# A change to a kernel

A Trainium2 kernel in Tile. Each change is traced through the code before it is run; then its result is given, and at the end why.

## The inputs

From the reference program:

~~~python
D_MODEL = 1024
BATCH = 1
SEQ = 2048
DEPTH = 1
CHUNK = 64
D_MIX = D_MODEL
D_SSM = D_MIX // 2
D_ATT = D_MIX - D_SSM
SSM_GROUP = 16
N_SSM_GROUPS = D_SSM // SSM_GROUP
SSM_STATE = 64
HEAD_DIM = 64
N_HEADS = D_ATT // HEAD_DIM
LEFT_CHUNKS = 8
BAND = (LEFT_CHUNKS + 1) * CHUNK
MAX_REL = 128
D_FF = -(-8 * D_MODEL // (3 * 256)) * 256
D_IN = D_SSM + 3 * D_ATT
EPS = 1e-6
DT_MIN = 1e-3
DT_MAX = 1e-1
kernel_name = "hymba_s5_chunked_attention_block"
_drawn_inputs = setup_inputs
def setup_inputs(seed: int = 0) -> dict:
    key = jax.random.key(seed)
    ks = jax.random.split(key, 24)
    f32 = jnp.float32
    L, G, P, H = DEPTH, N_SSM_GROUPS, SSM_STATE, SSM_GROUP
    def nrm(k, shape, scale):
        return jax.random.normal(k, shape, f32) * scale
    def gain(k, n):
        return 1.0 + 0.05 * jax.random.normal(k, (L, n), f32)
    lam_re = -0.5 + 0.01 * jax.random.normal(ks[3], (L, G, P), f32)
    lam_im = math.pi * jnp.arange(P, dtype=f32)[None, None, :] + 0.01 * jax.random.normal(ks[4], (L, G, P), f32)
    log_dt = jax.random.uniform(ks[5], (L, G), f32, math.log(DT_MIN), math.log(DT_MAX))
    return {
        "x": jax.random.normal(ks[0], (BATCH, SEQ, D_MODEL), f32),
        "norm_mix_g": gain(ks[1], D_MODEL),
        "w_in": nrm(ks[2], (L, D_MODEL, D_IN), D_MODEL ** -0.5),
        "ssm_lam_re": lam_re,
        "ssm_lam_im": lam_im,
        "ssm_log_dt": log_dt,
        "ssm_b_re": nrm(ks[6], (L, G, P, H), (2.0 * H) ** -0.5),
        "ssm_b_im": nrm(ks[7], (L, G, P, H), (2.0 * H) ** -0.5),
        "ssm_c_re": nrm(ks[8], (L, G, H, P), (2.0 * P) ** -0.5),
        "ssm_c_im": nrm(ks[9], (L, G, H, P), (2.0 * P) ** -0.5),
        "ssm_d": nrm(ks[10], (L, G, H), 1.0),
        "ssm_w_glu": nrm(ks[11], (L, D_SSM, D_SSM), D_SSM ** -0.5),
        "ssm_b_glu": nrm(ks[12], (L, D_SSM), 0.02),
        "attn_rel_bias": nrm(ks[13], (L, N_HEADS, 2 * MAX_REL + 1), 0.5),
        "norm_ssm_out_g": gain(ks[14], D_SSM),
        "norm_att_out_g": gain(ks[15], D_ATT),
        "w_out": nrm(ks[16], (L, D_MIX, D_MODEL), D_MIX ** -0.5),
        "norm_ffn_g": gain(ks[17], D_MODEL),
        "w_gate": nrm(ks[18], (L, D_MODEL, D_FF), D_MODEL ** -0.5),
        "w_up": nrm(ks[19], (L, D_MODEL, D_FF), D_MODEL ** -0.5),
        "w_down": nrm(ks[20], (L, D_FF, D_MODEL), D_FF ** -0.5),
        "norm_final_g": 1.0 + 0.05 * jax.random.normal(ks[21], (D_MODEL,), f32),
    }
def setup_inputs(seed=0):
    import zlib
    import numpy as np
    out = dict(_drawn_inputs(seed))
    spreads = {}
    factors = {'ssm_lam_re': 200.0,
     'ssm_b_glu': 8.0,
     'ssm_lam_im': 35.184,
     'ssm_log_dt': 40.232,
     'ssm_b_re': 49.168,
     'ssm_b_im': 49.328,
     'ssm_c_re': 49.432,
     'ssm_c_im': 49.312}
    for name, (base, spread) in spreads.items():
        noise = np.random.default_rng([zlib.crc32(name.encode()), seed]).standard_normal(out[name].shape)
        drawn = base * np.exp(spread * noise) if base else spread * noise
        out[name] = __import__('jax').numpy.asarray(drawn.astype(out[name].dtype))
    for name, factor in factors.items():
        out[name] = (out[name] * factor).astype(out[name].dtype)
    return out
~~~

## The kernel

This version passes the check below. Parts that the changes do not touch are left out, as marked.

~~~python
import math
from contextlib import ExitStack
from itertools import chain, cycle, islice
import concourse.bass as bass
import concourse.tile as tile
from concourse import mybir
from concourse.masks import make_identity
F32 = mybir.dt.float32
F32R = mybir.dt.float32r
I32 = mybir.dt.int32
AF = mybir.ActivationFunctionType
ALU = mybir.AluOpType
AX = mybir.AxisListType
P = 128
SEQ, D = 2048, 1024
KT = D // P
DS = 512
NG, CH, NS = 32, 16, 64
NPR = NG // 2
L = 8
NC = SEQ // L
GB, GP = 4, 2
H, HD = 8, 64
SB = 512
NSB = SEQ // SB
FF = 2816
NF = FF // P
HALF = 1024
EPS = 1e-6
LAG = 2
WB = 3
OPEN, GSTART = 119, 122
R1 = 13
SGB = 2
ON_POOL = 2, 5, 7
RA1, RA2 = 2, 12
QS = 4, 5, 6, 7, 0, 1, 2, 3
HTA = -12, -9
HTS = -8, -6
HTP = 2
LIGHT = 0.8
SL = 1
LPH = 2
V0 = 0, 4
DB, XB = 3, 2
SW = 15
CUT = -8, -2, 2, 7, 13, 19, 24
CUTL = -8, -2, 2, 7, 13, 19, 23
ORDER = "sptf"
PINA = True
YL = 8
YX = 9
X1B = 6
TAIL = (0, 512), (512, 256), (768, 256)
MAGIC = 12582912.0
F2 = NF // 2
SB_, CB_, GB_ = 5, 5, 10
DG = 3
DGROUPS = (3, 3, 3, 2), (3, 3, 3)
LATER = 230
TAILF = 9, 10, 20, 21
class Ordered:
    def __init__(self, tc):
        self.tc = tc
    def matmul(self, *a, **b):
        return self.tc.keep_in_program_order(self.tc.nc.tensor.matmul(*a, **b))
    def transpose(self, *a, **b):
        return self.tc.keep_in_program_order(self.tc.nc.tensor.transpose(*a, **b))
class Pinned:
    def __init__(self, tc, eng):
        self.tc, self.eng = tc, eng
    def __getattr__(self, name):
        f = getattr(self.eng, name)
        return lambda *a, **b: self.tc.keep_in_program_order(f(*a, **b))
class K:
    def __init__(self, tc, io):
        self.tc, self.nc, self.io = tc, tc.nc, io
        self.n = 0
        self.te = Ordered(tc)
        self.ta = self.te if PINA else tc.nc.tensor
        self.V, self.A, self.Q = (Pinned(tc, e) for e in (tc.nc.vector, tc.nc.scalar, tc.nc.sync))
    def pk(self):
        return self.tc.alloc_tile_pool(name="pk", bufs=1, side="right", reuse_waits="tile")
    def t(self, pool, tag, shape, dt=F32, **kw):
        self.n += 1
        return pool.tile(list(shape), dt, tag=tag, name=f"{tag}_{self.n}", **kw)
def f32(ap):
    return ap.bitcast(F32)
def newton(k, pool, ps, n, w, V=None):
    V = V or k.nc.vector
# ... lines 91 to 101 left out
def tok_sums(k, te, ps, c, sq):
    for i in range(4):
        te.matmul(ps[:, c + i : c + i + 1], sq[:, i * P : (i + 1) * P], k.ones[:], start=True, stop=True)
def spread(k, te, pb, o, c):
    for i in range(4):
        te.transpose(pb[:, i * P : (i + 1) * P], o[:, c + i : c + i + 1].to_broadcast([P, P]), k.ident[:])
def rstd_steps(k, te, psum, pool, tag, sq, n, out, then=None, **kw):
    nt = out.shape[-1] // P
    ps = k.t(psum, *tag, **kw)
    sqs = sq if isinstance(sq, list) else [sq]
    for i in range(nt):
        for m, sq in enumerate(sqs):
            te.matmul(ps[:, i : i + 1], sq[:, i * P : (i + 1) * P], k.ones[:], start=m == 0, stop=m == len(sqs) - 1)
    with k.tc.high_priority():
        o = newton(k, pool, ps[:, :nt], n, nt)
    yield
    pb = k.t(then or psum, *tag, **kw)
    for i in range(nt):
        te.transpose(pb[:, i * P : (i + 1) * P], o[:, i : i + 1].to_broadcast([P, P]), k.ident[:])
    k.nc.scalar.copy(out, pb[:, : nt * P])
    yield
def mm3(te, out, whi, wlo, xhi, xlo, first, last, **kw):
    te.matmul(out, whi, xhi, start=first, stop=False, **kw)
    te.matmul(out, whi, xlo, start=False, stop=False, **kw)
    te.matmul(out, wlo, xhi, start=False, stop=last, **kw)
def split(k, hi, lo, raw, lo_eng=None, hi_eng=None):
    nc = k.nc
    (hi_eng or nc.scalar).copy(hi, raw)
    (lo_eng or nc.gpsimd).tensor_tensor(lo, raw, f32(hi), op=ALU.subtract)
def ssm_prologue(k, ident, S):
    tc, nc, io = k.tc, k.nc, k.io
    V = nc.vector
    with tc.tile_pool(name="pro", bufs=1) as p:
        lr, li, ld = (k.t(p, n, [P, NPR]) for n in ("lr", "li", "ld"))
        nc.gpsimd.dma_start(lr[:], io["lam_re"])
        nc.gpsimd.dma_start(li[:], io["lam_im"])
        nc.gpsimd.dma_start(ld[:], io["log_dt"])
        br, bi, cr, ci = (k.t(p, n, [P, NPR, CH]) for n in ("br", "bi", "cr", "ci"))
        nc.gpsimd.dma_start(br[:], io["b_re"])
        nc.gpsimd.dma_start(bi[:], io["b_im"])
        nc.gpsimd.dma_start(cr[:], io["c_re"])
        nc.gpsimd.dma_start(ci[:], io["c_im"])
        ddt = k.t(p, "ddt", [CH, NG])
        nc.gpsimd.dma_start(ddt[:], io["ssm_d"])
        yield
        V.tensor_scalar(ci[:], ci[:], -1.0, None, op0=ALU.mult)
        cnt = [0]
        def sm(dt=F32):
            cnt[0] += 1
            return k.t(p, f"s{cnt[0]}", [P, NPR], dt)
        def ts(in0, s1, s2=None, op0=ALU.mult, op1=ALU.add):
            o = sm()
            if s2 is None:
                V.tensor_scalar(o[:], in0[:], s1, None, op0=op0)
            else:
                V.tensor_scalar(o[:], in0[:], s1, s2, op0=op0, op1=op1)
            return o
        def tt(a, b, op):
            o = sm()
            V.tensor_tensor(o[:], a[:], b[:], op=op)
            return o
        def stt(a, s, b, op0, op1):
            o = sm()
            V.scalar_tensor_tensor(o[:], a[:], s, b[:], op0=op0, op1=op1)
            return o
        def rnd(a, s):
            m = ts(a, s, MAGIC, ALU.mult, ALU.add)
            return ts(m, MAGIC, None, ALU.subtract)
        def poly(r, cs):
            o = ts(r, cs[0], cs[1])
            for c in cs[2:]:
                o = tt(o, r, ALU.mult)
                o = ts(o, c, None, ALU.add)
            return o
        def pow2(kk):
            f = ts(kk, 127.0, 8388608.0, ALU.add, ALU.mult)
            i = sm(I32)
            V.tensor_copy(i[:], f[:])
            return i
# ... lines 181 to 228 left out
        fi = tt(tt(tt(ai, lr, ALU.mult), tt(a1, li, ALU.mult), ALU.subtract), rden, ALU.mult)
        def cmul(our, oui, xr, xi, yr, yi, shape, neg=False, eng=V, tag="cm"):
            n = math.prod(shape)
            w = 576 if eng is V else 64
            ops = (ALU.add, ALU.subtract) if neg else (ALU.subtract, ALU.add)
            def v(m):
                a = k.t(p, tag + m, [P, w])[:, :n]
                if len(shape) == 3:
                    return a.rearrange("p (a b c) -> p a b c", a=shape[0], b=shape[1])
                return a.rearrange("p (a b) -> p a b", a=shape[0])
            for out, op, y1, y2 in ((our, ops[0], yr, yi), (oui, ops[1], yi, yr)):
                t1, t2 = v("1"), v("2")
                eng.tensor_tensor(t1, xr, y1, op=ALU.mult)
                eng.tensor_tensor(t2, xi, y2, op=ALU.mult)
                eng.tensor_tensor(out, t1, t2, op=op)
        def transposes(pk, b_, wt):
            bst = k.t(pk, "bst", [P, 8, 2, NS], bufs=2)
            for q in range(4):
                ps = k.t(k.pro_psum, "pp", [P, 512])[:].rearrange("p (a b) -> p a b", a=4)
                for c in range(2):
                    k.te.transpose(ps[:, c, :], wt[c][:, q].rearrange("p j c -> p (j c)"), ident[:])
                nc.scalar.copy(bst[:, 2 * q : 2 * q + 2].rearrange("p g c n -> p c g n"), ps[:, :2].rearrange("p c (g n) -> p c g n", g=2))
                if q % 2:
                    yield
            nc.gpsimd.dma_start(S["bst"][b_], bst[:].rearrange("p g c n -> p (g c n)"))
        bbr, bbi = k.t(p, "bbr", [P, NPR, CH]), k.t(p, "bbi", [P, NPR, CH])
        def bc(a, n):
            return a.unsqueeze(2).to_broadcast([P, NPR, n])
# ... lines 257 to 262 left out
        def extend(tr, ti, base, n, **kw):
            def b(a):
                return a[:, :, base : base + 1].to_broadcast([P, NPR, n])
            o = 1 if tr.shape[2] == 9 else 0
            cmul(tr[:, :, base + 1 : base + 1 + n], ti[:, :, base + 1 : base + 1 + n],
                 tr[:, :, o : o + n], ti[:, :, o : o + n], b(tr), b(ti), [NPR, n], **kw)
# ... lines 269 to 271 left out
        def pc(a, qs, n):
            return a[:, qs, :n].unsqueeze(3).to_broadcast([P, 4, n, CH])
        def rc(a, qs):
            return a[:, qs, L - 1 :: -1].unsqueeze(3).to_broadcast([P, 4, L, CH])
        def cc(a, qs, n):
            return a[:, qs].unsqueeze(2).to_broadcast([P, 4, n, CH])
        for g2 in range(2):
            for c, bt in ((0, bbr), (1, bbi)):
                nc.gpsimd.dma_start(S["bb"][:, g2, c].rearrange("q n m -> n q m"), bt[g2 * NS : (g2 + 1) * NS])
        yield
        def products(out, n, xr, xi, yr, yi, neg):
            ops = (ALU.add, ALU.subtract) if neg else (ALU.subtract, ALU.add)
            t1, t2 = (k.t(p, m, [P, 576])[:, : 64 * n].rearrange("p (a b c) -> p a b c", a=4, b=n) for m in ("cm1", "cm2"))
            for o, op, y1, y2 in ((out[0], ops[0], yr, yi), (out[1], ops[1], yi, yr)):
                k.V.tensor_tensor(t1, xr, y1, op=ALU.mult)
                yield
                k.V.tensor_tensor(t2, xi, y2, op=ALU.mult)
                yield
                k.V.tensor_tensor(o, t1, t2, op=op)
                yield
        def pair(n):
            ts = [k.t(p, f"vw{i}", [P, 576], bufs=4)[:, : 64 * n] for i in range(2)]
            return ts, [t.rearrange("p (a b c) -> p a b c", a=4, b=n) for t in ts]
        for b_ in range(4):
# ... lines 296 to 298 left out
            for g2 in range(2):
                for c in range(2):
                    nc.gpsimd.dma_start(S["v"][qs, g2, c].rearrange("q n m -> n q m"),
                                      vt[c][g2 * NS : (g2 + 1) * NS].rearrange("n q k c -> n q (k c)"))
        wts = []
# ... lines 304 to 308 left out
        a8 = S["a8"]
        G, kw = nc.gpsimd, dict(eng=nc.gpsimd, tag="cp")
        G.tensor_copy(a8[:, 0, :, 0:1], pr[:, :, 8:9])
        G.tensor_copy(a8[:, 1, :, 0:1], pi[:, :, 8:9])
# ... lines 313 to 321 left out
        kt = k.t(pk, "kt", [CH, 8, P], bufs=5)
        nc.gpsimd.memset(kt[:], 0.0)
        for b_ in range(4):
            nc.gpsimd.dma_start(S["kt"][:, 8 * b_ : 8 * b_ + 8, 0], kt[:])
        bb = k.t(pk, "bbg", [P, NG, CH])
        nc.sync.dma_start(bb[:], S["bb"].rearrange("q g c n m -> (c n) (q g) m"))
# ... lines 328 to 335 left out
        for b_ in range(4):
# ... lines 337 to 345 left out
            V.tensor_tensor(kt[:, :, :CH], kt[:, :, :CH], dm[:, gs], op=ALU.add)
            nc.gpsimd.dma_start(S["kt"][:, gs, 1], kt[:])
        for b_ in range(4):
            yield from transposes(pk, b_, wts[b_])
        pk.release()
RING = "hi0x", "lo0x", "hi1x", "lo1x", "hi2x", "lo2x", "xt", "xt"
def u_phase(k, ident, S, aw, front):
    tc, nc, io = k.tc, k.nc, k.io
    with ExitStack() as cx:
        po = cx.enter_context(tc.tile_pool(name="uo", side="right", bufs=1, reuse_waits="tile"))
        p1 = cx.enter_context(tc.tile_pool(name="u1", side="right", bufs=1, reuse_waits="tile"))
        psum = cx.enter_context(tc.tile_pool(name="ups", bufs=6, space=bass.MemoryType.PSUM, reuse_waits="tile"))
        psum2 = cx.enter_context(tc.tile_pool(name="ups2", bufs=2, space=bass.MemoryType.PSUM, reuse_waits="tile"))
# ... lines 359 to 361 left out
        te, V, A, Q = k.te, k.V, k.A, k.Q
        X, ST, pbs = {}, {}, {}
        def ring(q):
            return k.t(aw, RING[q], [P, SB], bufs=2 if q > 5 else 1)
        def pair(b, q):
            pool, x = (po, "o") if b % 2 else (aw, "")
            return tuple(k.t(pool, f"{n}{q}{x}", [P, 512], F32R) for n in ("hi", "lo"))
        def load(b):
            xts = [ring(q) for q in range(KT)]
            for q, xt in enumerate(xts):
                Q.dma_start(xt[:], io["xp"][q * P : (q + 1) * P, 2 * b : 2 * b + 2, :].rearrange("p j c -> p (j c)"))
            return xts
        def operands(b, xts, work=0, each=None):
            X[b] = []
            for q, xt in enumerate(xts):
                hi, lo = pair(b, q)
                A.copy(hi[:], xt[:])
                V.tensor_tensor(lo[:], xt[:], f32(hi[:]), op=ALU.subtract)
                X[b].append((hi, lo))
                do(work)
                if each:
                    each(q)
# ... lines 384 to 399 left out
        def squares(b):
            ST[b] = ss = k.t(p1, "ss", [P, 4], bufs=4)
            for i in range(2):
                xn = k.t(aw, "w", [P, 2, D], bufs=WB)
                Q.dma_start(xn[:], io["x"].rearrange("(h p j) d -> j h p d", p=P, j=L)[2 * b + i].rearrange("h p d -> p h d"))
                for h in range(2):
                    A.activation(xn[:, h], xn[:, h], AF.Square, accum_out=ss[:, 2 * i + h : 2 * i + h + 1])
        def mm(b, f, ps, q):
            fs = slice(f * P, (f + 1) * P)
            mm3(te, ps[:], wh[:, q, fs], wl[:, q, fs], X[b][q][0][:], X[b][q][1][:], q == 0, q == KT - 1)
        def sums(b):
            ST[b] = newton(k, p1, ST[b][:], D, 4, V)
        def spread_(b):
            ps = k.t(psum2, "pp", [P, 512])
            spread(k, te, ps, ST[b], 0)
            pbs[b] = pb = k.t(p1, "pb", [P, 512], bufs=3)
            A.copy(pb[:], ps[:])
            A.copy(rsn[:, 2 * b : 2 * b + 2, :], pb[:].rearrange("p (j c) -> p j c", j=2))
        def evac(b, f, ps):
            us = k.t(p1, "us", [P, 2, NC], bufs=4)
            V.tensor_tensor(us[:], ps[:].rearrange("p (j c) -> p j c", j=2), pbs[b][:].rearrange("p (j c) -> p j c", j=2), op=ALU.mult)
            nc.gpsimd.dma_start(S["u"][f * P : (f + 1) * P, 2 * b : 2 * b + 2, :], us[:])
        def group(b, f, roots=None):
            ps = k.t(psum, "ps", [P, 512])
            for q in range(KT):
                if q == 4 and roots is not None:
                    spread_(roots)
                mm(b, f, ps, q)
            return ps
        def evacs(b, pss):
            for f in range(4):
                evac(b, f, pss[f])
        pss = [k.t(psum, "ps", [P, 512]) for _ in range(4)]
        pro = ssm_prologue(k, ident, S)
        def do(n):
            for _ in range(n):
                next(pro)
# ... lines 437 to 449 left out
        held = now + [group(1, 2), group(1, 3)]
# ... lines 451 to 458 left out
        held = now + [group(2, 2), group(2, 3, 2)]
# ... lines 460 to 468 left out
def ssm_unit(k, p, psum, S, b, eng):
    nc = k.nc
    F = GB * CH
    U = k.t(p, "U", [P, GB, NC])
    def load(out, in_):
        ins = nc.sync.dma_start(out, in_)
        if b == 0:
            k.tc.keep_in_program_order(ins)
# ... lines 477 to 486 left out
    for _ in range(YL):
        yield
    X = k.t(p, "X", [P, 2, GP, NC])
    for q in range(GP):
        ps = k.t(psum, "pj", [P, 2, NC], bufs=2)
        for g2 in range(2):
            k.ta.matmul(ps[:, g2, :], bst[:, 2 * q + g2, :], U[:, 2 * q + g2, :], start=True, stop=True)
        for g2 in range(2):
# ... lines 495 to 501 left out
    def step(dst, src, e, n):
        ar = a8[:, 0, qs, (0, 7, 15)[e]].unsqueeze(1).to_broadcast([P, 2, GP]).unsqueeze(3).to_broadcast([P, 2, GP, n])
        aw = S["sw"][:, e, :, qs].unsqueeze(3).to_broadcast([P, 2, GP, n])
        t = k.t(p, "st1", [P, 2, GP, NC // 8])
        t2 = k.t(p, "st2", [P, 2, GP, NC // 8])
        eng.tensor_tensor(t[:, :, :, :n], src, ar, op=ALU.mult)
        eng.tensor_tensor(t2[:, :, :, :n], src[:, ::-1], aw, op=ALU.mult)
        eng.tensor_tensor(dst, dst, t[:, :, :, :n], op=ALU.add)
        eng.tensor_tensor(dst, dst, t2[:, :, :, :n], op=ALU.add)
    def carry(dst, end, i0, n):
        for c in range(2):
            for e in range(2):
                t = k.t(p, "fx", [P, GP, NC // 8, 7])[:, :, :n]
                pw = a8[:, c if e == 0 else 1 - c, qs, i0 : i0 + 7].unsqueeze(2).to_broadcast([P, GP, n, 7])
                eng.tensor_tensor(t, end[:, e].unsqueeze(3).to_broadcast([P, GP, n, 7]), pw, op=ALU.mult)
                eng.tensor_tensor(dst[:, c], dst[:, c], t, op=ALU.subtract if e == 1 and c == 0 else ALU.add)
            yield
# ... lines 519 to 532 left out
    XG = k.XG
    XGv = XG[:].rearrange("p (q g) c -> p q g c", g=2)
    for g2 in range(2):
        for c in range(2):
            eng.dma_start(XGv[c * NS : (c + 1) * NS, :, g2, 1:], X[g2 * NS : (g2 + 1) * NS, c, :, : NC - 1])
    for _ in range(YX):
        yield
    Y = k.t(p, "X", [P, GB, NC])
    for q in range(GP):
        ps = k.t(psum, "pj", [P, 2, NC], bufs=2)
        for g2 in range(2):
# ... lines 544 to 551 left out
SSM_N = YL + GP + 7 + 7 + 3 + 4  + YX + GP
class Unit:
    def __init__(self, gen, n, s0, s1, pre=0, done=0, light=1):
        self.gen, self.n, self.s0, self.s1, self.pre, self.done = gen, n, s0, s1, pre, done
        self.room = lambda a, b: sum(light if s % 4 == LPH else 1 for s in range(a, b))
    def advance(self, s):
        if s < self.s0 - self.pre:
            return
        want = 1
        if s >= self.s0:
            want += math.ceil((self.n - 1) * self.room(self.s0, s + 1) / self.room(self.s0, self.s1) - 1e-9)
        if s >= self.s1 - 1:
            want = self.n + 1
        while self.done < want:
            self.done += 1
            if next(self.gen, self) is self:
                self.done = 1 << 30
def att_phase(k, ident, S):
    tc, nc, io = k.tc, k.nc, k.io
    with ExitStack() as cx:
        aw = tc.alloc_tile_pool(name="aw", reuse_waits="tile", bufs=1, side="right")
        hT, vts, qk, keep = {}, {}, {}, {}
        def load_w(sb, n):
            w = k.t(aw, "w", [P, 2, 1024], F32R, bufs=WB)
            if sb == 0:
                raw = k.t(aw, "raw", [P, 1024], bufs=2)
                pin = n in (0, 4)
                (k.Q if pin else nc.sync).dma_start(raw[:], io["w_qk"][n] if n < 8 else io["w_v"][n - 8])
                split(k, w[:, 0], w[:, 1], raw[:], k.V if pin else k.wlo_eng, k.A if pin else None)
                keep[n] = w
            else:
                nc.sync.dma_start(f32(w[:]), S["ws"][n])
            return w[:, 0], w[:, 1]
        def keep_w(n):
            if n in keep:
                (k.Q if n in (0, 4) else nc.sync).dma_start(S["ws"][n], f32(keep.pop(n)[:]))
        def hT_unit(sb, q0=0, q1=KT):
# ... lines 589 to 591 left out
            V, A, Q = (k.V, k.A, k.Q) if sb == 0 else (nc.vector, nc.scalar, nc.sync)
            def load(q):
                if q < q1:
                    x = RING[q] if sb == 0 and q < 2 * DB else None
                    xts[q] = k.t(aw, x, [P, SB]) if x else k.t(aw, "xt", [P, SB], bufs=XB)
                    Q.dma_start(xts[q][:], io["xt"][q * P : (q + 1) * P, ts])
# ... lines 598 to 600 left out
            def low(q):
                V.tensor_tensor(lo[q][:], xts[q][:], f32(hi[q][:]), op=ALU.subtract)
# ... lines 603 to 658 left out
        QK_N = 1 + 2 * KT
# ... lines 660 to 684 left out
        V_N = 1 + 4 * 4
# ... lines 686 to 688 left out
        def load_nb(h):
            nb = k.t(aa, "nb", [P, 640], bufs=2)
            nc.sync.dma_start(nb[:], S["nbm"][h])
            return nb
# ... lines 693 to 760 left out
        def pv_scale(st):
            sb, pr, _, _ = st
            ya, rb = yas[sb, pr], rbs.pop((sb, pr))
            pb = k.t(psum, "pj", [P, 512], bufs=2)
            for i in range(4):
                k.ta.transpose(pb[:, i * P : (i + 1) * P], rb[:, i].rearrange("p h d -> p (h d)"), ident[:])
            nc.vector.tensor_tensor(ya[:], ya[:], pb[:], op=ALU.mult)
            nc.sync.dma_start(S["ya"][sb, pr * P : (pr + 1) * P, :], ya[:])
# ... lines 769 to 771 left out
        def table():
            corner = k.t(aw, "corner", [64, 64])
            nc.gpsimd.memset(corner[:], 1e30)
            k.Q.dma_start(S["nbm"][:], bass.AP(S["nb"].tensor, S["nb"].offset + 1, [[768, H], [1, P], [1, 640]]))
            for m in range(2):
                k.Q.dma_start(S["nbm"][:, m * 64 : m * 64 + 64, m * 576 : m * 576 + 64].rearrange("h p c -> p h c"), corner[:].unsqueeze(1).to_broadcast([64, H, 64]))
        def operands():
            for _ in hT_unit(0):
                pass
            table()
        pro = u_phase(k, ident, S, aw, (lambda: next(first), operands))
        pfs = cx.enter_context(tc.tile_pool(name="apf", bufs=2, space=bass.MemoryType.PSUM, reuse_waits="tile"))
        pps = k.pro_psum = tc.alloc_tile_pool(name="apro", bufs=6, space=bass.MemoryType.PSUM, reuse_waits="tile")
        v0 = v_unit(0, 0)
        for n, _ in enumerate(first):
            if n == 3:
                next(v0)
        for _ in pro:
            pass
        pps.release()
        pv = cx.enter_context(tc.tile_pool(name="av", reuse_waits="tile", bufs=8))
        aa = cx.enter_context(tc.tile_pool(name="aa", reuse_waits="tile", bufs=1))
        sp = tc.alloc_tile_pool(name="ssm", reuse_waits="tile", bufs=1)
        psum = cx.enter_context(tc.tile_pool(name="aps", bufs=1, space=bass.MemoryType.PSUM, reuse_waits="tile"))
        psum2 = cx.enter_context(tc.tile_pool(name="aps2", bufs=1, space=bass.MemoryType.PSUM, reuse_waits="tile"))
        units = []
        for sb in range(NSB):
            g0 = sb * 32
            C = CUT if sb < NSB - 1 else CUTL
# ... lines 801 to 810 left out
        N = len(steps)
# ... lines 812 to 831 left out
PY, PZ = 8, 1
MIX_N = 17 + PY + PZ
def mix_phase(k, S, bank):
    tc, nc, io = k.tc, k.nc, k.io
    te = k.te
    with ExitStack() as cx:
        rx = ExitStack()
        my = rx.enter_context(tc.tile_pool(name="my", reuse_waits="tile", bufs=1, side="right"))
        mz = rx.enter_context(tc.tile_pool(name="mz", reuse_waits="tile", bufs=1, side="right"))
# ... lines 841 to 844 left out
        BIG = ("big", [P, 1024])
        W, Wg = {}, {}
        def load_wg():
            for q in range(4):
                wgh, wgl = Wg[q] = k.t(my, f"wgh{q}", [P, DS], F32R), k.t(my, f"wgl{q}", [P, DS], F32R)
                raw = k.t(mz, "sg", [P, DS], bufs=SGB)
                nc.sync.dma_start(raw[:], io["w_glu"][q * P : (q + 1) * P, :])
                split(k, wgh[:], wgl[:], raw[:], nc.vector)
        def load_wo(n, pool, tag, **kw):
            raw = k.t(pool, tag, [P, 1024], **kw)
            nc.sync.dma_start(raw[:], io["w_out"][QS[n] * P : (QS[n] + 1) * P, :])
            return raw
        def split_wo(raws):
            for n, q in enumerate(QS):
                W[q] = k.t(mx, f"woh{q}", [P, D], F32R), k.t(mx, f"wol{q}", [P, D], F32R)
                raw = raws[n] if n < len(raws) else load_wo(n, wr, "xt")
                split(k, W[q][0][:], W[q][1][:], raw[:], nc.vector if n % 2 else nc.gpsimd)
        def squares(src):
            sq = k.t(mz, "sq", [P, SB], bufs=2)
            for f in range(4):
                if f == 0:
                    nc.scalar.activation(sq[:], src[f], AF.Square)
                else:
                    t = k.t(mz, "sg", [P, SB], bufs=SGB)
                    nc.scalar.activation(t[:], src[f], AF.Square)
                    (nc.gpsimd if f == 2 else nc.vector).tensor_tensor(sq[:], sq[:], t[:], op=ALU.add)
            return sq
        class B:
            pass
        yrs = [None]
        def load(sb, one=False):
            b = B()
            b.o = {}
# ... lines 878 to 883 left out
            yv = b.yr = yrs[0][:, :, :, (sb % 2) * 64 : (sb % 2 + 1) * 64]
            fs = [slice(0, 4)] if one else [slice(f, f + 1) for f in range(4)]
            for s in fs:
                nc.scalar.activation(yt[:, s].rearrange("p f (c j) -> p f c j", j=L), yv[:, s].rearrange("p f j c -> p f c j"), AF.Gelu_apprx_tanh)
            for f in range(4):
                gh, gl = k.t(my, f"gh{f}", [P, SB], F32R), k.t(my, f"gl{f}", [P, SB], F32R)
                split(k, gh[:], gl[:], b.ys[f], nc.vector)
                b.g.append((gh, gl))
            return b
        def load_a(b, sb):
            b.ya = [k.t(mw, f"ya{f}", [P, SB])[:] for f in range(4)]
            for f in range(4):
                nc.sync.dma_start(b.ya[f], S["ya"][sb, f * P : (f + 1) * P])
            b.sqa = squares(b.ya)
        def glu(b, bank, late=False):
            def by8(a):
                return a.rearrange("p (a b) -> p a b", a=L)
# ... lines 901 to 919 left out
        def rstd1(b, c, ps):
            tok_sums(k, te, ps, 0, b.sqs if c else b.sqa)
            with tc.high_priority():
                b.o[c] = newton(k, mz, ps[:, :4], DS, 4)
        def rstd2(b, c, pb):
            for f, (y, g) in enumerate(zip((b.ya, b.ys)[c], (ga, gs)[c : c + 1] * 4)):
                nc.vector.scalar_tensor_tensor(y, y, g[:, f : f + 1], pb, op0=ALU.mult, op1=ALU.mult)
        def big():
            return k.t(psum, *BIG)
        def norm(b, n):
            ps = big()
            pcs = [ps[:, 512 * c : 512 * c + 512] for c in range(2)]
            if n:
                for c in range(2):
                    spread(k, te, pcs[c], b.o[c], 0)
            for c in range(2):
                (rstd2 if n else rstd1)(b, c, pcs[c])
        def mixed(b, c):
            for n, (q, y) in enumerate(zip(QS[4 * c : 4 * c + 4], (b.ya, b.ys)[c])):
                mt = k.t(mx, f"m{q}", [P, 2, SB], F32R)
                mh, ml = b.m[q] = mt[:, 0], mt[:, 1]
                split(k, mh, ml, y, nc.gpsimd if n % 2 else nc.vector)
        def w_out(sb, b, i):
            ts = slice(sb * SB, (sb + 1) * SB)
# ... lines 944 to 961 left out
            else:
                nc.scalar.activation(xt[:], xt[:], AF.Square)
                nc.gpsimd.tensor_tensor(b.sa[:], b.sa[:], xt[:, :512], op=ALU.add)
            nc.gpsimd.tensor_tensor(b.sa[:], b.sa[:], xt[:, 512:], op=ALU.add)
            yield
        def next_block(sb):
            b = load(sb)
            load_a(b, sb)
            for _ in glu(b, big):
                pass
            return b
        def pre_tiles():
            while True:
                for f in range(4):
                    for m in "hl":
                        yield k.t(my, f"g{m}{f}", [P, SB])
                t = k.t(my, "yr", [P, 4, L, 128])[:].rearrange("p a b c -> p (a b c)")
                for i in range(8):
                    yield t[:, i * SB : (i + 1) * SB]
        load_wg()
        yield
        mw = rx.enter_context(tc.tile_pool(name="mw", reuse_waits="tile", bufs=2, side="right"))
        wr = rx.enter_context(tc.tile_pool(name="wr", reuse_waits="tile", bufs=2, side="right"))
# ... lines 985 to 987 left out
        for _ in range(PY):
            yield
        for n, _ in enumerate(glu(b, bank, True)):
# ... lines 991 to 998 left out
        for _ in range(PZ):
            yield
        def bk():
            nonlocal psum
            psum = k.psum
            return bank() if psum is None else big()
        for n, _ in enumerate(glu(nxt, bk, True)):
# ... lines 1006 to 1013 left out
        load_a(nxt, 1)
        xr = pre = None
        for sb in range(NSB):
            if sb:
                b.m = {}
                mixed(b, 0)
            if sb == 0:
                held = [w_out(0, b, 2 * n) for n in range(2)]
                next(held[0])
                ps = big()
                spread(k, te, ps[:, :512], b.o[1], 0)
                with tc.high_priority():
                    rstd2(b, 1, ps[:, :512])
                    mixed(b, 1)
                next(held[1])
            else:
                mixed(b, 1)
            for n in range(4):
                if n == 0 and 0 < sb < NSB - 1:
                    nxt = next_block(sb + 1)
                if sb or n > 1:
                    for _ in w_out(sb, b, 2 * n):
                        pass
                else:
                    next(held[n])
                if n in (0, 1) and xr:
                    next(xr)
                if n in (1, 2) and sb + 1 < NSB:
                    norm(nxt, n - 1)
                for _ in range(PRE0.get((sb, n), 0)):
                    next(pre)
                if (sb, n) == (NSB - 1, 1):
                    rx.close()
                    k.ga1 = tc.alloc_tile_pool(name="ga1", reuse_waits="tile", bufs=1, side="right")
                    k.gr = tc.alloc_tile_pool(name="gr", reuse_waits="tile", bufs=2, side="right")
                    wr = cx.enter_context(tc.tile_pool(name="wr2", reuse_waits="tile", bufs=2, side="right"))
                    k.hT = build(k, S, 0, k.ga1, EARLY)
            if sb < NSB - 1:
                xr = rstd_steps(k, te, psum, k.mf, BIG, b.sa[:], D, S["rsn"][:, sb * SB : (sb + 1) * SB])
            if sb == 1:
                pre = pre_steps(k, S, 0, pre_tiles().__next__, True)
            k.last = b.sa[:]
            b = nxt
B11, B21, T2, T1, T3, B22, T4 = range(7)
EARLY, LATE = (B11, T1, T2, B21, T3), (B22, T4)
PRE0 = {(2, 1): 1, (2, 2): 1, (2, 3): 1, (3, 0): 2, (3, 1): 1}
def in_turn(n, load, first, second):
    for q in range(n + 1):
        if q:
            second(q - 1)
        if q < n:
            load(q)
            yield
            first(q)
        yield
def weight_steps(k, S, tile, tile1):
    nc = k.nc
    V = nc.vector
    st = {}
    def put(f, n, a):
        nc.sync.dma_start(S["wc"][f, n], a[:])
    def load(f):
        st[f] = []
        for r, c in ((0, 0), (0, 1), (F2, 0), (F2, 1)):
            a = tile()
            nc.sync.dma_start(a[:], k.io["w_down"][(f + r) * P : (f + r + 1) * P, c * 512 : (c + 1) * 512])
            st[f].append(a)
    def first(f):
        a11, a21, a12, a22 = st[f]
        for n, a in ((B11, a11), (B21, a12), (T4, a22)):
            put(f, n, a)
        s1 = tile1()
        V.tensor_tensor(s1[:], a21[:], a22[:], op=ALU.add)
        put(f, T1, s1)
        V.tensor_tensor(a21[:], a11[:], a21[:], op=ALU.subtract)
        put(f, T3, a21)
        st[f].append(s1)
    def second(f):
        a11, _, a12, _, s1 = st.pop(f)
        V.tensor_tensor(a11[:], s1[:], a11[:], op=ALU.subtract)
        put(f, T2, a11)
        V.tensor_tensor(a12[:], a12[:], a11[:], op=ALU.subtract)
        put(f, B22, a12)
    for m, f in enumerate(TAILF):
        k.Q.dma_start(S["wt"][m], k.io["w_down"][f * P : (f + 1) * P, :])
    yield from in_turn(F2, load, first, second)
def pre_steps(k, S, hf, tile, deep, tile1=None):
    nc = k.nc
    V = nc.vector
    t0 = hf * HALF
    st = {}
    def put(q, n, b):
        nc.sync.dma_start(S["hc"][hf, n, :, q], b)
    def load(q):
        st[q] = []
        for r, c in ((0, 0), (0, 1), (4, 0), (4, 1)):
            b = tile()[:]
            ts = slice(t0 + c * 512, t0 + c * 512 + 512)
            nc.sync.dma_start(b, S["x1"][(q + r) * P : (q + r + 1) * P, ts])
            st[q].append((b, q + r, ts))
    def first(q):
        for b, r, ts in st[q]:
            V.scalar_tensor_tensor(b, b, k.gf[:, r : r + 1], S["rsn"][:, ts], op0=ALU.mult, op1=ALU.mult)
        b11, b12, b21, b22 = st[q] = [b for b, _, _ in st[q]]
        for n, b in ((B11, b11), (B21, b21), (B22, b22)):
            put(q, n, b)
        t = (tile1 or tile)()[:]
        V.tensor_tensor(t, b12, b11, op=ALU.subtract)
        put(q, T1, t)
        V.tensor_tensor(b12, b22, b12, op=ALU.subtract)
        put(q, T3, b12)
        st[q].append(t)
    def second(q):
        b11, b12, b21, b22, t = st.pop(q)
        V.tensor_tensor(b22, b22, t, op=ALU.subtract)
        put(q, T2, b22)
        V.tensor_tensor(b21, b21, b22, op=ALU.subtract)
        put(q, T4, b21)
    if deep:
        for q in range(6):
            for d, f in ((2, second), (1, first), (0, load)):
                if 0 <= q - d < 4:
                    f(q - d)
            yield
    else:
        yield from in_turn(4, load, first, second)
def build(k, S, hf, pool, ns):
    hT = {}
    for n in ns:
        hi, lo = hT[n] = tuple(k.t(pool, f"{m}{n}", [P, 4, 512], F32R) for m in ("hi", "lo"))
        with k.tc.high_priority():
            for q in range(4) if hf == 0 else (slice(0, 4),):
                k.nc.sync.dma_start(f32(lo[:, q]), S["hc"][hf, n, :, q])
        for q in range(4):
            split(k, hi[:, q], lo[:, q], f32(lo[:, q]), k.nc.vector)
    return hT
def gate_up_phase(k, S):
    tc, nc, io = k.tc, k.nc, k.io
    V, te = nc.vector, k.te
    with ExitStack() as cx:
        ga = cx.enter_context(tc.tile_pool(name="ga", reuse_waits="tile", bufs=1, side="right"))
        gp = cx.enter_context(tc.tile_pool(name="gp", reuse_waits="tile", bufs=4))
        g2 = cx.enter_context(tc.tile_pool(name="g2", reuse_waits="tile", bufs=2))
        gb = cx.enter_context(tc.tile_pool(name="gb", reuse_waits="tile", bufs=1))
        psum = {n: cx.enter_context(tc.tile_pool(name=f"gps{n}", bufs=b, space=bass.MemoryType.PSUM, reuse_waits="tile")) for n, b in (("W", 2), ("X", 3), ("Y", 3))}
        def bank(n):
            return k.t(psum[n], n, [P, 512])
        xr = rstd_steps(k, te, psum["X"], k.mf, ("X", [P, 512]), k.last, D, S["rsn"][:, (NSB - 1) * SB :])
        raws = cycle((k.gr,) * 2 + (g2,) * 2)
        class Proj:
            def __init__(self, hT, w, f, post):
                self.hT, self.post = hT, post
                r0, r1 = (k.t(next(raws), "raw", [P, 1024]) for _ in range(2))
                nc.sync.dma_start(r0[:], w[f])
                nc.sync.dma_start(r1[:], w[f + F2])
                self.a11, self.a12, a21, self.a22 = r0[:, :512], r0[:, 512:], r1[:, :512], r1[:, 512:]
                def s(x, y, op):
                    o = k.t(gb, "S", [P, 512], bufs=SB_)
                    V.tensor_tensor(o[:], x, y, op=op)
                    return o[:]
                self.s1 = s(a21, self.a22, ALU.add)
                self.s2 = s(self.s1, self.a11, ALU.subtract)
                self.s3 = s(self.a11, a21, ALU.subtract)
                self.s4 = s(self.a12, self.s2, ALU.subtract)
            def product(self, n, raw, ps, first):
                c = k.t(gb, "c", [P, 2, 512], F32R, bufs=CB_)
                split(k, c[:, 0], c[:, 1], raw)
                hi, lo = self.hT[n]
                for q in range(4):
                    cs = slice(q * P, (q + 1) * P)
                    mm3(te, ps[:], c[:, 0, cs], c[:, 1, cs], hi[:, q], lo[:, q], first and q == 0, q == 3, skip_group_check=True)
            def keep(self, ps):
                u = k.t(gb, "u", [P, 512], bufs=4)
                nc.scalar.copy(u[:], ps[:])
                return u
            def add(self, u, ps, r, c):
                V.tensor_tensor(u[:], u[:], ps[:], op=ALU.add)
                self.post(u, r, c)
            def one(self):
                self.x, self.y = bank("X"), bank("Y")
                self.product(B11, self.a11, self.x, True)
                self.u1 = self.keep(self.x)
                self.product(T1, self.s1, self.y, True)
            def two(self):
                w = bank("W")
                self.product(T2, self.s2, self.x, False)
                self.u2 = self.keep(self.x)
                self.product(B21, self.a12, w, True)
                self.add(self.u1, w, 0, 0)
                self.product(T3, self.s3, self.x, False)
                u3 = self.keep(self.x)
                self.add(u3, self.y, 1, 1)
            def three(self):
                self.product(B22, self.s4, self.y, False)
                self.add(self.u2, self.y, 0, 1)
                self.product(T4, self.a22, self.x, False)
                self.post(self.x, 1, 0)
        before = None
        tiles = (lambda: k.t(gp, "px", [P, 512])), (lambda: k.t(gb, "S", [P, 512], bufs=SB_))
        pre = chain(pre_steps(k, S, 1, tiles[0], False, tiles[1]), weight_steps(k, S, *tiles))
        for hf in range(2):
            hT = build(k, S, 1, k.ga1, EARLY) if hf else k.hT
            hT.update(build(k, S, hf, ga, LATE))
            for f in range(F2):
                gs = {}
                def gt():
                    return k.t(gb, "g", [P, 512], bufs=GB_)
                def gate(u, r, c, gs=gs):
                    g = gs[r, c] = gt()
                    nc.scalar.activation(g[:], u[:], AF.Silu)
                def up(u, r, c, gs=gs, hf=hf, f=f):
                    g = gs[r, c]
                    V.tensor_tensor(g[:], g[:], u[:], op=ALU.mult)
                    if hf and f + r * F2 in TAILF:
                        nc.sync.dma_start(S["h"][TAILF.index(f + r * F2), :, c * 512 : (c + 1) * 512], g[:])
                        return
                    def put(n, b):
                        nc.sync.dma_start(S["hq"][hf, f, n], b[:])
                    if (r, c) == (0, 0):
                        put(B11, g)
                    elif (r, c) == (1, 1):
                        put(B22, g)
                    elif (r, c) == (0, 1):
                        t1, t2 = gt(), gt()
                        V.tensor_tensor(t1[:], g[:], gs[0, 0][:], op=ALU.subtract)
                        put(T1, t1)
                        V.tensor_tensor(t2[:], gs[1, 1][:], t1[:], op=ALU.subtract)
                        put(T2, t2)
                        V.tensor_tensor(g[:], gs[1, 1][:], g[:], op=ALU.subtract)
                        put(T3, g)
                        gs["t2"] = t2
                    else:
                        put(B21, g)
                        t4 = gt()
                        V.tensor_tensor(t4[:], g[:], gs["t2"][:], op=ALU.subtract)
                        put(T4, t4)
                for w, post in (("w_gate", gate), ("w_up", up)):
                    p = Proj(hT, io[w], f, post)
                    p.one()
                    if before:
                        before.three()
                    p.two()
                    before = p
                    if hf or f > 1:
                        next(pre, None)
                if hf == 0 and f < 2:
                    next(xr)
        before.three()
    k.gr.release()
    k.ga1.release()
def down_phase(k, S):
    tc, nc, io = k.tc, k.nc, k.io
    V, te = nc.vector, k.te
    with ExitStack() as cx:
        fa = cx.enter_context(tc.tile_pool(name="fa", reuse_waits="tile", bufs=1))
        a0, r1, r2, a1 = (cx.enter_context(tc.tile_pool(name=n, reuse_waits="tile", bufs=b, side="right")) for n, b in (("a0", 1), ("r1", 4), ("r2", 6), ("a1", 1)))
        ring = cycle((r1,) * 4 + (r2,) * 6)
        dx, dy = (cx.enter_context(tc.tile_pool(name=n, bufs=4, space=bass.MemoryType.PSUM, reuse_waits="tile")) for n in ("dx", "dy"))
        def bank(pool):
            return k.t(pool, "ps", [P, 512])
        def operand(src, lo_eng, early=False):
            g, n = src.shape[0], src.shape[2]
            t = k.t(next(ring), "hd", [P, 2 * DG * 512], F32R)
            hi, lo = (t[:, m * g * n : (m + 1) * g * n].rearrange("p (g c) -> p g c", g=g) for m in range(2))
            with tc.high_priority() if early else ExitStack():
                nc.sync.dma_start(f32(lo), src.rearrange("g p c -> p g c"))
            split(k, hi, lo, f32(lo), lo_eng)
            return hi, lo
        def group(hf, f0, g, acc, early):
            fs = slice(f0, f0 + g)
            x, y = [bank(dx) for _ in range(4)], None
            loaded = []
            for n, on_x, first, r, c in ((B11, 1, 1, 0, 0), (T1, 0, 1, 1, 1), (T2, 1, 0, 0, 1), (B22, 0, 0, 0, 1), (T3, 1, 0, 1, 1), (B21, 0, 1, 0, 0), (T4, 1, 0, 1, 0)):
                h = operand(S["hq"][hf, fs, n], V, early and n in (B11, T1))
                w = operand(S["wc"][fs, n], V if early else None, early and n in (B11, T1))
                if f0 == 0 and n != B22 and (r, c) not in loaded:
                    loaded.append((r, c))
                    load_acc(hf, acc, r, c)
                if not on_x and first:
                    y = [bank(dy) for _ in range(4)]
                for i, ps in enumerate(x if on_x else y):
# ... lines 1295 to 1298 left out
                    V.tensor_tensor(a, a, ps[:], op=ALU.add)
        def load_acc(hf, acc, r, c):
            if not acc:
                acc += [k.t((a0, a1)[hf], f"acc{i}", [P, HALF]) for i in range(KT)]
            for i in range(4 * r, 4 * r + 4):
                nc.sync.dma_start(acc[i][:, c * 512 : (c + 1) * 512], S["x1"][i * P : (i + 1) * P, hf * HALF + c * 512 : hf * HALF + (c + 1) * 512])
        def down(hs, ds, tiles, acc, t0, tn, end, mid=None):
            pss = [bank(dy if tiles[0] else dx) for _ in tiles]
            ts = slice(t0, t0 + tn)
            for n, ((hh, hl), (dh, dl)) in enumerate(zip(hs, ds)):
                if n == 2 and mid:
                    mid()
                for i, ps in zip(tiles, pss):
                    ic = slice(i * P, (i + 1) * P)
                    mm3(te, ps[:, :tn], dh[:, 0, ic], dl[:, 0, ic], hh[:, 0, ts], hl[:, 0, ts], n == 0, n == len(hs) - 1)
            for i, ps in zip(tiles, pss):
                V.tensor_tensor(acc[i][:, ts], acc[i][:, ts], ps[:, :tn], op=ALU.add)
                end.square(i)
        class End:
            def __init__(self, hf, acc, t0, tn):
                self.acc, self.n, self.ts, self.out = acc, tn, slice(t0, t0 + tn), slice(hf * HALF + t0, hf * HALF + t0 + tn)
                self.sa, self.then = [], dx if hf else None
            def square(self, i):
                n, m = self.n, (i + 1) % 2 if self.n <= 256 and i > 1 else 0
                if i == 0 or i == 1 and n <= 256:
                    self.sa.append(k.t(fa, "sb", [P, 256]) if i else k.t(k.mf, "sa", [P, 512], bufs=2))
                    nc.scalar.activation(self.sa[i][:, :n], self.acc[i][:, self.ts], AF.Square)
                else:
                    t = k.t(fa, "sg", [P, 512], bufs=2)
                    nc.scalar.activation(t[:, :n], self.acc[i][:, self.ts], AF.Square)
                    (nc.gpsimd if m else nc.vector).tensor_tensor(self.sa[m][:, :n], self.sa[m][:, :n], t[:, :n], op=ALU.add)
            def sums(self):
                self.rs = k.t(fa, "rs", [P, 512])
                self.r = rstd_steps(k, k.te, dy, fa, ("ps", [P, 512]), self.sa, D, self.rs[:, : self.n], self.then)
                next(self.r)
                for i in ON_POOL:
                    v = self.acc[i][:, self.ts]
                    nc.scalar.activation(v, v, AF.Copy, scale=k.go[:, i : i + 1])
            def products(self):
                next(self.r)
                for i, a in enumerate(self.acc):
                    v = a[:, self.ts]
                    if i in ON_POOL:
                        nc.gpsimd.tensor_tensor(v, v, self.rs[:, : self.n], op=ALU.mult)
                    else:
                        nc.vector.scalar_tensor_tensor(v, v, k.go[:, i : i + 1], self.rs[:, : self.n], op0=ALU.mult, op1=ALU.mult)
                    nc.sync.dma_start(io["out"][i * P : (i + 1) * P, self.out], a[:, self.ts])
        ends = []
        for hf in range(2):
            acc = []
            f0 = 0
            for n, g in enumerate(DGROUPS[hf]):
                group(hf, f0, g, acc, (hf, n) == (0, 0))
                f0 += g
                if n in (0, 1):
                    for e in ends:
                        (e.sums, e.products)[n]()
            if hf == 0:
                ends = [End(hf, acc, t, 512) for t in (0, 512)]
                for e in ends:
                    for i in range(KT):
# ... lines 1360 to 1371 left out
def block_kernel(tc, io, phases="pusamf"):
    nc = tc.nc
    k = K(tc, io)
    k.ssm_eng, k.wlo_eng = nc.gpsimd, nc.vector
    with ExitStack() as cx:
        dram = cx.enter_context(tc.tile_pool(name="dram", bufs=1, space=bass.MemoryType.DRAM))
        cp = cx.enter_context(tc.tile_pool(name="const", bufs=1))
        k.t(cx.enter_context(tc.tile_pool(name="edge", bufs=1, side="right")), "edge", [P, 56])
        def pp():
            return tc.tile_pool(name="psum", bufs=4, space=bass.MemoryType.PSUM, reuse_waits="tile")
        S = {
# ... lines 1383 to 1385 left out
            "bst": k.t(dram, "bsts", [4, P, 8 * P]), "v": k.t(dram, "vs", [NPR, 2, 2, NS, 9 * CH]),
            "hc": k.t(dram, "hc", [2, 7, P, 4, 512]), "h": k.t(dram, "hs", [4, P, HALF]), "ws": k.t(dram, "wss", [12, P, 2, 1024]),
            "hq": k.t(dram, "hq", [2, F2, 7, P, 512]), "wc": k.t(dram, "wc", [F2, 7, P, 512]), "wt": k.t(dram, "wt", [4, P, HALF]),
            "bb": k.t(dram, "bbs", [NPR, 2, 2, NS, CH]), "kt": k.t(dram, "kts", [CH, NG, 2, P]),
        }
# ... lines 1391 to 1401 left out
        with tc.tile_pool(name="nbp", bufs=1) as p:
# ... lines 1403 to 1406 left out
        with tc.tile_pool(name="powers", bufs=1) as p:
# ... lines 1408 to 1410 left out
        with tc.tile_pool(name="mf", reuse_waits="tile", bufs=1) as mf:
            with pp() as psum, tc.tile_pool(name="mx", reuse_waits="tile", bufs=1) as mx:
# ... lines 1413 to 1418 left out
def layout(inputs):
    import numpy as np
    a = {n: np.ascontiguousarray(v) for n, v in inputs.items()}
    def pairs(v):
        return np.ascontiguousarray(v.reshape(NPR, 2, NS, -1).transpose(1, 2, 0, 3).reshape(P, NPR, -1))
    def cols(v):
        return np.ascontiguousarray(v.reshape(-1, P).T)
    def blocks(v, r, c):
        v = v.reshape(v.shape[0] // r, r // P, P, -1, c).transpose(0, 3, 2, 1, 4)
        return v.reshape(-1, P, r // P * c)
    r = {
        "x": a["x"][0], "xt": a["x"][0].T, "xp": a["x"][0].reshape(NC, L, D).transpose(2, 1, 0), "w_u": a["w_in"][0][:, :DS],
        "w_qk": blocks(a["w_in"][0][:, DS : 3 * DS], D, P), "w_v": blocks(a["w_in"][0][:, 3 * DS :], D // 2, 256), "w_glu": a["ssm_w_glu"][0], "w_out": a["w_out"][0],
        "w_gate": blocks(a["w_gate"][0], D, P), "w_up": blocks(a["w_up"][0], D, P), "w_down": a["w_down"][0],
        "g_mix": cols(a["norm_mix_g"][0]), "g_ffn": cols(a["norm_ffn_g"][0]), "g_final": cols(a["norm_final_g"]),
        "g_ssm": cols(a["norm_ssm_out_g"][0]), "g_att": cols(a["norm_att_out_g"][0]), "b_glu": cols(a["ssm_b_glu"][0]),
# ... lines 1435 to 1442 left out
def kernel(**inputs):
# ... lines 1444 to 1447 left out
    arrays, io = {}, {}
    for name, a in layout(inputs).items():
        arrays[f"in_{name}"] = a
        io[name] = nc.dram_tensor(f"in_{name}", a.shape, mybir.dt.from_np(a.dtype), kind="ExternalInput").ap()
    io["out"] = nc.dram_tensor("out", (D, SEQ), F32, kind="ExternalOutput").ap()
# ... lines 1453 to 1457 left out
~~~

## The check

Each version is built for the chip and then run in the instruction-level simulator with its race detector on. The run must end, and the outputs must be finite and agree with the reference within bounds. A version can fail by a data race, a semaphore race, a deadlock, NaN or inf, wrong values, a read of memory that it has not written, or a refusal by the build. The simulator fills memory that was never written with NaN and refuses most reads of bytes that still belong to an earlier tile. Tile gives a tile its slot at its first write; tiles of one tag take their slots in the order in which the code first writes them, while other ready work may be reordered; a deadlock over slots is found when the kernel is built.

## Change 1, to the kernel above

~~~diff
--- before.py
+++ after.py
@@ -54,6 +54,7 @@
 TAIL = (0, 512), (512, 256), (768, 256)
 MAGIC = 12582912.0
 F2 = NF // 2
+BOTH = (0, 0), (0, F2 - 1), (1, 0)
 SB_, CB_, GB_ = 5, 5, 10
 DG = 3
 DGROUPS = (3, 3, 3, 2), (3, 3, 3)
@@ -1247,15 +1248,22 @@
                         t4 = gt()
                         V.tensor_tensor(t4[:], g[:], gs["t2"][:], op=ALU.subtract)
                         put(T4, t4)
-                for w, post in (("w_gate", gate), ("w_up", up)):
-                    p = Proj(hT, io[w], f, post)
-                    p.one()
+                turns = ("w_gate", gate), ("w_up", up)
+                both = (hf, f) in BOTH
+                for ws in (turns,) if both else ((t,) for t in turns):
+                    ps = [Proj(hT, io[w], f, post) for w, post in ws]
+                    for p in ps:
+                        p.one()
                     if before:
                         before.three()
-                    p.two()
+                    for p in ps:
+                        p.two()
+                    for p in ps[:-1]:
+                        p.three()
                     before = p
                     if hf or f > 1:
-                        next(pre, None)
+                        for _ in ws:
+                            next(pre, None)
                 if hf == 0 and f < 2:
                     next(xr)
         before.three()
~~~

### Trace

1. The diff, hunk by hunk.
- Hunk 1 adds `BOTH = (0, 0), (0, F2 - 1), (1, 0)`. With `NF = 22` and `F2 = 11` this is (0,0), (0,10), (1,0).
- Hunk 2 changes the turn loop of `gate_up_phase`. On a `both` trip the gate and up `Proj` are built together. The order becomes g.one, u.one, before.three, g.two, u.two, g.three, and u.three is left to the next trip. It touches the PSUM pools W (2 slots), X (3), Y (3); the SBUF tags "S" (5), "c" (5), "u" (4), "g" (10), "raw" (`k.gr` 2, `g2` 2); the dict `gs`; the name `p`; and the count of `next(pre)`.

2. `before = p`. The last loop to bind `p` is `for p in ps[:-1]`.
- Single trip: `ps[:-1]` is empty, so `p` keeps its value from the `two` loop, the only Proj. This equals the old behaviour.
- `both` trip: `ps[:-1]` is `[gate]`, so `p` is the gate Proj after the loop. `before` then names the gate Proj, whose `three` has already run.
- This corrects step 1: on the next trip `before.three()` runs gate.three a second time, and up.three is never called.

3. Trace-time order of `gs` on trip (0,0), where `before` is None.
- g.two posts gate (0,0) and (1,1), which fills `gs[0,0]` and `gs[1,1]`.
- u.two posts up (0,0) and (1,1); both keys exist.
- g.three posts gate (0,1) and (1,0). No key is missing.
- The repeated gate.three only assigns `gs[r, c] = gt()` again. The Python trace raises nothing here.

4. Tag "S", `bufs=SB_` = 5, trip (0,0). Each constructor writes s1 to s4 on `V`. Two constructors write eight tiles in the order g.s1, g.s2, g.s3, g.s4, u.s1, u.s2, u.s3, u.s4.
- The first five take the five slots.
- u.s2 needs a release. g.s1 is read by `s2 = s(self.s1, ...)` and by the split in `product(T1, self.s1, ...)` of g.one.
- `V = nc.vector` is unpinned in this function, and `split` uses `nc.scalar` and `nc.gpsimd`, so that split may be scheduled ahead of u.s2. g.s1 frees and u.s2 gets its slot.
- u.s3 needs the next release: g.s2 (split in g.two, T2) or u.s1 (after u.s2 and the T1 split of u.one).

5. Do those splits have "c" slots? `CB_` = 5, first written in code order: c1 g.B11, c2 g.T1, c3 u.B11, c4 u.T1, c5 g.T2, c6 g.B21, c7 g.T3, c8 u.T2, c9 u.B21, c10 u.T3, c11 g.B22, c12 g.T4.
- c1 to c5 need g.a11, g.s1, u.a11, u.s1, g.s2, all of which have slots. Their splits free g.s1, u.s1 (after u.s2) and g.s2.
- So u.s2, u.s3 and u.s4 all obtain slots without a matmul. "S" does not deadlock on this trip.
- "raw": g takes two `k.gr` tiles and u two `g2` tiles, four slots in all. The next Proj waits for g's a22 split (c12), which follows from PE progress.

6. PSUM on trip (0,0). X: g.x, u.x, two of three slots. Y: g.y, u.y, two of three. W: two tiles, each freed by its `add`. `next(xr)` at f = 0 takes the third X tile and frees it once `newton` has read it; `newton` is partly left out. The banks suffice.

7. Tag "u", 4 slots, written in the order g.u1, u.u1 (one), g.u2, g.u3 (g.two), u.u2, u.u3 (u.two).
- u.u2 needs a release. g.u1 frees after `add(self.u1, w, 0, 0)` and its Silu, both in g.two. g.u3 frees after its own add and Silu.
- u.u2 and u.u3 get those slots.

8. Tile lifetimes under step 2's finding. A tile is released after all its accessors.
- Up Proj: u.x is last read by `keep` (u3), u.y by `add(u3, self.y, 1, 1)`, u.u2 has only its write. All free early.
- Gate Proj: g.x, g.y, g.u2, g.s4 and the raw tile holding g.a22 live until the repeated `three`, which comes after `p.one()` of trip (0,1).

9. Does the longer life of g's raw tile close a cycle? `raws = cycle((k.gr,) * 2 + (g2,) * 2)`. The third Proj, gate of f = 1, draws r0 and r1 from `k.gr`, which has `bufs=2`.
- g.r0 (a11, a12) is last read in g.two (B21 split) and by s4, so it frees. The new r0 loads.
- g.r1 holds a22. It is read by `product(T4, self.a22, ...)` in the repeated `three`, so it stays live until that split.
- The new r1 needs that slot. The new `s1 = s(a21, self.a22)` needs the new r1. `product(T1, self.s1, ...)` of the new p.one needs s1.

10. The order of "c" on trip (0,1): c13 new.B11, c14 new.T1, c15 repeated g.B22, c16 repeated g.T4.
- c16 is first written by `nc.scalar.copy(hi, raw)` from g.a22. Tiles of one tag are first written in code order, so c16's write comes after c14's.
- c14's write reads new.s1, which reads new.r1, whose DMA waits for a `k.gr` slot.
- The two `k.gr` slots are held by new.r0 and g.r1. g.r1 frees only after c16's split. new.r0 frees only after `s2`, `s3`, `s4` of the new Proj, which need new.s1 or new.r1.
- The chain is c16, c14, new.s1, new.r1, release of g.r1, c16. It is a cycle on every schedule.
- In the old order `before` always held the other raw pool: the new Proj's pool belonged to the Proj two turns back, whose `three` had been traced one turn earlier. The stale `before` breaks that alternation.

11. What lies behind the deadlock.
- up.three never runs for the three `both` trips, so `S["hq"][hf, f, n]` for T1, T2, T3, B21, T4 is never written. `down_phase` reads these through `operand(S["hq"][hf, fs, n], ...)`; the body of `group` is partly left out. This would be an unwritten read or NaN, met only at run time.
- The repeated three would add B22 and T4 twice into g.y and g.x with `first` False.

12. Remaining places. `next(pre, None)` runs once per element of `ws`, two per f as before, under the same condition. At (0,10) `before` is the up Proj of f = 9, which holds `g2` r1 while the new up Proj draws from `g2`; its T1 split precedes before's T4 split in "c" order, which is the same cycle. X and Y would be full at three live tiles there. No new operand, engine or shape appears, and no pool grows.

13. Weighing. The slot cycle of step 10, between `k.gr` "raw" and tag "c", arises at trip (0,1) and holds on every schedule; step 12 shows a second one that does not depend on the stale `before`. A deadlock over slots is found when the kernel is built, before the simulator could meet the unwritten `hq` slices. The forecast is a deadlock.

Verdict before the run: it deadlocks (chance of passing: 1 in 100).

### Result

The version deadlocked.

~~~text
DeadlockException: Deadlock detected!
Tile raw_2295_10853 (needed by I-10855, InstDMACopy from kernel.py::1169) is waiting for a slot of tag 'raw' of pool 'gr' (bufs=2); all of that tag's slots are held by raw_2250_10591, raw_2294_10852.
Tile raw_2367_11287 (needed by I-11289, InstDMACopy from kernel.py::1168) is waiting for a slot of tag 'raw' of pool 'g2' (bufs=2); all of that tag's slots are held by raw_2317_10989, raw_2318_10990.
Tile px_2413_11587 (needed by I-11588, InstDMACopy from kernel.py::1113) is waiting for a slot of tag 'px' of pool 'gp' (bufs=4); all of that tag's slots are held by px_2363_11279, px_2364_11281, px_2365_11283, px_2366_11285.
If the tiles on a line above must be live at the same time, raise bufs= for their tag or give some of them another tag.
  line 1461, in kernel: with tile.TileContext(nc) as tc:
~~~

## Trying a fix

Step 10 found it: raw_2295_10853, the r1 of line 1169, waits in `gr` (bufs=2) behind raw_2294_10852 and raw_2250_10591, kept for the stale `before.three()` of step 2. Step 12's `g2` cycle remains at (0, 10) and (1, 0), so `before.three()` must also precede the up constructor.

~~~diff
--- before.py
+++ after.py
@@ -1252,14 +1252,16 @@
                 both = (hf, f) in BOTH
                 for ws in (turns,) if both else ((t,) for t in turns):
-                    ps = [Proj(hT, io[w], f, post) for w, post in ws]
-                    for p in ps:
+                    ps = []
+                    for w, post in ws:
+                        p = Proj(hT, io[w], f, post)
                         p.one()
-                    if before:
-                        before.three()
+                        if before and not ps:
+                            before.three()
+                        ps.append(p)
                     for p in ps:
                         p.two()
                     for p in ps[:-1]:
                         p.three()
-                    before = p
+                    before = ps[-1]
                     if hf or f > 1:
                         for _ in ws:
~~~

Each Proj now gets `three` once, and the old up Proj frees its `g2` slots before the new one loads. `BOTH` still pairs the `two` calls. The new risk is S: before.s4, four gate tiles and four up tiles share five slots, but the B22, T1 and T2 splits free them in "c" order. X and Y hold two tiles, tag u at most four. Tiles of `pre` also use S and release without PE. A pass is likely. Chance of passing: 87 in 100.

The patched version passed the check.

The build now orders all instructions and every check passes; the patched version was not run on a chip. The patch cures the fault for the check and keeps the paired `two` calls, but at (0, 10) and (1, 0) up's `one` no longer precedes `before.three()`. No run tested the two halves alone. In "kept for the stale", only raw_2250_10591 qualifies. "X and Y hold two tiles" omits the `xr` tile, possibly a third in X.

## Why change 1 failed

The check's rule that tiles of one tag are first written in code order decides the case: a "c" tile of a deferred `three` cannot be written before the "c" tiles of a `one` traced ahead of it. Before the change two things protected these lines. Each `Proj` ended its `three` before the next draw from its pool, and `before` always held the other pool.

On a chip. The build stops while the instructions are being ordered, so no program exists and nothing reaches a chip.

The trace in hindsight. Step 2 found the stale `before`, and steps 9 and 10 followed it to the deciding cycle. Step 1's "u.three is left to the next trip" is false, as step 2 itself corrected. The orders and slot counts of steps 4 and 7 recount correctly. Step 5's last point is wrong about the release: the next `Proj` waits not only for c12 but also for the repeated T4 split c16. Step 6 rested on the partly left-out `newton`, step 11 on the partly left-out `group`; neither decided the outcome. The unwritten `hq` slices of step 11 and the `g2` cycle of step 12 follow from the code, but no run showed either. Step 12 names the `g2` cycle only at (0,10); once `before` is bound to the last `Proj`, (1,0) has it too, with the up `Proj` of (0,10) in `before`. In change 1 as written, `before` holds the gate `Proj` of (0,10) there, so at (1,0) the cycle is the `gr` one of step 10. The patched version removes both places.

To carry over. When a software-pipelined loop is regrouped, check which object a carried name such as `before = p` holds after the last inner loop that rebinds it. Then check that no new load needs a slot whose holder is last read by a deferred step that the code orders, through a shared tag, behind a consumer of that load.
